# A change to a kernel

A Trainium2 kernel in raw Bass. Each change is traced through the code before it is run; then its result is given, and at the end why.

## The inputs

From the reference program:

~~~python
D_MODEL = 1024
BATCH = 1
SEQ = 256
DEPTH = 2
N_MIXERS = 2
MLA_HEADS = 8
MLA_Q_RANK = 384
MLA_KV_RANK = 256
MLA_NOPE_DIM = 128
MLA_ROPE_DIM = 64
MLA_V_DIM = 128
ROPE_THETA = 10000.0
MOBA_HEADS = 8
MOBA_HEAD_DIM = D_MODEL // MOBA_HEADS
MOBA_BLOCK = 256
MOBA_TOP_K = 3
REL_BUCKETS = 32
REL_MAX_DISTANCE = 1024
D_FF = 4 * D_MODEL
Q_BLOCK = 128
RMS_EPS = 1e-6
N_MLA_LAYERS = (DEPTH + 1) // 2
N_MOBA_LAYERS = DEPTH // 2
DEPTH_2 = 1
GRID_W = 64
CTX_LEN = 256
EPS = 1e-6
NA_HEADS = 8
HEAD_DIM = 64
NA_WIDTH = NA_HEADS * HEAD_DIM
NA_ROWS = 8
NA_COLS = 16
SSD_HEADS = 8
SSD_HEAD_DIM = 64
SSD_WIDTH = SSD_HEADS * SSD_HEAD_DIM
SSD_GROUPS = 2
SSD_STATE = 128
SSD_CONV = 3
SSD_CHUNK = 128
GN = SSD_GROUPS * SSD_STATE
XBC_WIDTH = SSD_WIDTH + 2 * GN
MIX_WIDTH = NA_WIDTH + SSD_WIDTH
IN_WIDTH = 3 * NA_WIDTH + SSD_WIDTH + XBC_WIDTH + 2 * SSD_HEADS
D_FF_2 = 2816
FFN_CONV = 3
_drawn_inputs = setup_inputs
def setup_inputs(seed=0):
    out = dict(first_inputs(seed))
    for name, value in second_inputs(seed + 1).items():
        if name != "x":
            out[name + "_2"] = value
    return out
def setup_inputs(seed=0):
    import zlib
    import numpy as np
    out = dict(_drawn_inputs(seed))
    spreads = {}
    factors = {'mla_q_a_norm': 5.154,
     'mla_kv_a_norm': 3.461,
     'mla_q_nope_norm': 5.835,
     'mla_q_rope_norm': 8.0,
     'mla_k_nope_norm': 7.248,
     'mla_k_rope_norm': 8.0,
     'moba_q_norm': 8.0,
     'moba_k_norm': 8.0,
     'ctx_2': 5.284,
     'ada_b_2': 4.563,
     'norm1_w_2': 3.671,
     'rpb_2': 8.0,
     'ssd_conv_b_2': 57.518,
     'a_log_2': 3.469,
     'ssd_d_2': 64.0,
     'ssd_norm_w_2': 5.502,
     'norm2_w_2': 3.37,
     'ffn_conv_b_2': 35.345}
    for name, (base, spread) in spreads.items():
        noise = np.random.default_rng([zlib.crc32(name.encode()), seed]).standard_normal(out[name].shape)
        drawn = base * np.exp(spread * noise) if base else spread * noise
        out[name] = __import__('jax').numpy.asarray(drawn.astype(out[name].dtype))
    for name, factor in factors.items():
        out[name] = (out[name] * factor).astype(out[name].dtype)
    return out
~~~

## The kernel

This version passes the check below. Parts that the changes do not touch are left out, as marked.

~~~python
import math
from contextlib import ExitStack
import numpy as np
import concourse.bass as bass
from concourse import mybir
F32 = mybir.dt.float32
F32R = mybir.dt.float32r
I32 = mybir.dt.int32
ALU = mybir.AluOpType
ACT = mybir.ActivationFunctionType
AX = mybir.AxisListType
P = 128
T = 256
D = 1024
# ... lines 15 to 20 left out
NA = 512
# ... lines 22 to 36 left out
        out[name] = at
        at += n
    out[None] = at
    return out
# ... lines 41 to 48 stand in the diff
        seq += [(0, s + 1)] if s + 1 < steps else []
        seq.append((1, s))
    return seq
SMALL = [("t5a", 6), ("h0", 4), ("t5b", 18), ("cT", 3), ("kpe", 1), ("qn", 4), ("qp", 2), ("kn", 4), ("att0", 24), ("m0", 4), ("d0", 4),
         ("h1", 4), ("q1", 4), ("k1", 4), ("att1", 24), ("m1", 4), ("d1", 4), ("hx", 4), ("dtrow", 1),
         ("cum", 1), ("cumcol", 1), ("later", 1), ("xsrow", 5), ("state", 2), ("cb", 2),
         ("nq", 2), ("nk", 2), ("na", 32), ("seg", 8), ("yoff", 4), ("yT", 2), ("m2", 4), ("d2", 4)]
def plan():
# ... lines 57 to 62 left out
    for name, n, units, group in GEMMS:
# ... lines 64 to 82 left out
        unit += units
        if name == "mlp0":
            first_unit["ada0"] = unit
            unit += 3
# ... lines 87 to 93 stand in the diff
MLPS = {"mlp0": "d0", "mlp1": "d1"}
GC, GU, RELEASED, SU = plan()
ROOTS = [(0, 2), (2, 8), (8, 40), (40, 48), (48, 56), (0, 2), (0, 2), (8, 40), (0, 2), (0, 2), (0, 2), (0, 2), (0, 2), (0, 2)]
HI0 = dict(h0=0, cT=4, m0=7, h1=11, m1=15, hc=19, hx=23, yT=27, m2=29)
LO = dict(h0=4, m0=8, h1=28, m1=32, hc=52, hx=56, m2=60)
# ... lines 99 to 104 stand in the diff
        seq.append(("P", h))
        if h + 3 < H:
            seq.append(("S", h + 3))
        seq.append(("O", h))
# ... lines 109 to 128 left out
def program(nc, weights, x_in, ctx_in, cols_in, rows_in, consts_in, select_in, pos_col_in, t5_pos_in, t5_cols_in, rpb_in, gates_dram,
            final_dram, t5_dram, out):
    with ExitStack() as stack:
# ... lines 132 to 146 left out
        stat = sbuf("stat", [P, 384])
# ... lines 148 to 174 left out
        xn = view(work, 4096, 2, D)
# ... lines 176 to 193 left out
        nv = view(arena, 2048, 2, NA)
        ncv = view(arena, 3072, 2, NA)
# ... lines 196 to 227 left out
        def act_pair(which, k, a, n):
            return tuple(acts[:, which, p, k * T + a:k * T + a + n] for p in range(2))
# ... lines 230 to 236 left out
        gemm_ready, down_used = sem("gemm_ready"), sem("chunk_used")
# ... lines 238 to 240 left out
        act_hi, act_lo = sem("activation_hi_ready"), sem("activation_lo_ready")
# ... lines 242 to 250 left out
        x_normed = [sem(f"x_normed{t}") for t in range(2)]
# ... lines 252 to 267 left out
        def gbank(u):
            return ps[u % 4]
        def sbank(u):
            return ps[4 + u % 4]
        def gemm_out(eng, u, i=None):
            eng.wait_ge(gemm_ready, u + 1 if i is None else 4 * i + (u + 1))
        def gemm_gone(eng, u):
            eng.wait_ge(gemm_free[u % 4], u // 4 + 1)
# ... lines 276 to 294 left out
        def released(eng, c, i=None, per=0):
            kind, value = RELEASED[c]
            semaphore = {"gemm": gemm_ready, "down": down_used, "small": small_ready}[kind]
# ... lines 298 to 303 left out
        CHUNKS = GC["glu"] + KF2
        def quarters_of(n):
            return att[:, 2048 + 512 * n:2560 + 512 * n].rearrange("p (a b) -> p a b", a=4)
        def place(name, n):
            return (4 * (n // 2), n % 2) if name in RAW else (4 * (n % 2), n // 2)
        def tokens_of(which, part_, k, t):
            return acts[:, which, part_, :].rearrange("p (k n) -> p k n", n=T)[:, k:k + 4, t * P:(t + 1) * P]
        block = stack.enter_context(nc.Block())
        @block.sync
        def _(sp):
# ... lines 314 to 340 left out
            for j in range(3):
                load("mlp1", j)
            sp.wait_ge(gemm_ready, GU["mlp1"])
            sp.dma_start(ctx, ctx_in).then_inc(ctx_in_sb, 16)
# ... lines 345 to 351 stand in the diff
            small_out(sp, SU["nk"] + 1)
            sp.dma_start(select, select_in).then_inc(select_in_sb, 16)
            load("out", 2)
            load("out", 3)
            load("glu", 0)
            load("glu", 1)
            sp.wait_ge(gemm_ready, GU["out"])
# ... lines 359 to 367 left out
            load("glu", 2)
            load_down(1)
            load("glu", 3)
            with sp.Fori(0, 4) as i:
                for step in range(2, 6):
                    load_down(step, i)
                    load("glu", step + 2, i, 4)
            load_down(18)
            load("glu", 20)
            load_down(19)
            load("glu", 21)
            load_down(20)
            load_down(21)
            for t in range(2):
                sp.wait_ge(out_ready, t + 1)
                sp.dma_start(out[:, t, :], xn[:, t, :]).then_inc(stored, 16)
            sp.wait_ge(stored, 32)
        @block.gpsimd
        def _(pool):
# ... lines 387 to 397 left out
            pool.wait_ge(act_lo, LO["m0"])
# ... lines 399 to 425 left out
        def _(pe):
# ... lines 427 to 429 left out
            def gemm_start(u, i=None):
                if u >= 4:
                    pe.wait_ge(gemm_free[u % 4], u // 4 if i is None else i + u // 4)
            def weights_in(c, i=None, pitch=0):
                pe.wait_ge(lo_ready, c + 1 if i is None else pitch * i + (c + 1))
            def slot(c, kts, width):
                return tuple(split[:, c % 2, p, 0:kts * width].rearrange("p (k n) -> p k n", k=kts) for p in range(2))
            def product(out_, a, b, first, last):
                pe.matmul(out_, a[0], b[0], start=first, stop=False)
                pe.matmul(out_, a[0], b[1], start=False, stop=False)
                return pe.matmul(out_, a[1], b[0], start=False, stop=last)
            def flip(u, pieces, large=False):
                (gemm_start if large else small_start)(u)
                for at, src in pieces:
                    k, m = src.shape[0], src.shape[1]
                    ins = pe.transpose((gbank if large else sbank)(u)[0:m, at:at + k], src, ident[0:k, 0:k])
                ins.then_inc(gemm_ready if large else small_ready, 1)
            def rows_to_cols(name, norm=0):
                for t in range(2):
                    if norm:
                        pe.wait_ge(x_normed[t], norm)
# ... lines 451 to 459 left out
            def rows_units(c, u, kts, width, piece, lhs, group=1, i=None, pitch=0, between=None):
                pieces = range(0, width, piece)
                for g in range(group):
                    weights_in(c + g, i, pitch)
                    w = slot(c + g, kts, width)
                    for m, a in enumerate(pieces):
                        for t in range(len(lhs)):
# ... lines 467 to 473 left out
                            if g == group - 1:
                                ins.then_inc(gemm_ready, 1)
                    if g < group - 1:
                        ins.then_inc(down_used, 1)
# ... lines 478 to 486 left out
            def rows_gemm(name, chunks, kts, width, piece, lhs, group=1):
                per = len(lhs) * (width // piece)
                for j in range(0, chunks, group):
                    rows_units(GC[name] + j, GU[name] + per * (j // group), kts, width, piece, lhs, group)
            def rows_of(which, kts=0):
                return [lambda k, t=t: act_pair(which, kts + k, t * P, P) for t in range(2)]
            def cols_unit(c, u, feats, which, i=None, pitch=0, start_=True):
# ... lines 494 to 499 left out
                ins.then_inc(gemm_ready, 1)
            def first_up(c, u, name):
                w = slot(c, KD, 256)
                gemm_start(u)
                for k0 in (0, 4):
                    pe.wait_ge(act_lo, LO[name] - 2 + k0 // 2)
# ... lines 506 to 509 left out
                ins.then_inc(gemm_ready, 1)
            def mlp(name, norm, steps, tiles, turns, after=None, then=None):
# ... lines 512 to 519 left out
                def down(n, s, i=None):
                    weights_in(c0 + n, i, 8)
                    pe.wait_ge(act_lo, LO0[name] + s + 1 if i is None else 4 * i + (LO0[name] + s + 1))
# ... lines 523 to 536 left out
                    if i is not None or s < steps - 1:
                        ins.then_inc(down_used, 1)
# ... lines 539 to 580 left out
            pe.wait_ge(act_lo, LO["h0"])
# ... lines 582 to 591 left out
            rows_gemm("mla_uq", 4, 3, 384, 384, rows_of(1))
            rows_gemm("mla_ukv", 2, 2, 1024, 512, rows_of(1, 3))
# ... lines 594 to 599 left out
            for n in range(2):
                flip(SU["qp"] + n, [(T * a + P * t, xn[:, t, (2 * n + a) * P:(2 * n + a + 1) * P])
# ... lines 602 to 621 left out
            def modulation(layer, n):
                u = GU[f"ada{layer}"]
                if n == 29:
# ... lines 625 to 627 left out
                    gemm_start(u)
                    m = 0
                    for chunk in ((6, 7, 8, 9) if layer else (0, 1, 2, 3, 12, 13, 14, 15)):
                        for f in range(4):
                            ins = pe.matmul(gbank(u)[:, m:m + 1], part[:, chunk, f * P:(f + 1) * P],
                                            const("ones", 0, 1), start=True, stop=True)
                            m += 1
                    ins.then_inc(gemm_ready, 1)
                    for g, chunk in enumerate((10, 11) if layer else (4, 5)):
                        gemm_start(u + 1 + g)
                        pe.matmul(gbank(u + 1 + g)[:, :], const("ones"), part[:, chunk, :], start=True, stop=True)\
                            .then_inc(gemm_ready, 1)
            mlp("mlp0", "m0", 16, 2, 3, lambda n: modulation(0, n), "h1")
            pe.wait_ge(act_lo, LO["h1"] - 2)
            with pe.Fori(0, 3) as i:
                for j in range(2):
                    rows_units(GC["qkv"] + 2 * j, GU["qkv"] + 2 * j, 4, 512, 512, rows_of(0), 2, i, 4,
                               between=lambda: pe.wait_ge(act_lo, LO["h1"]))
# ... lines 646 to 660 left out
            def modulation_and_context(n):
                modulation(1, n)
                if n == 30:
                    pe.wait_ge(normed, 4)
                    for t in range(2):
                        for half in range(2):
# ... lines 667 to 674 stand in the diff
            gemm_start(u)
            w = slot(c, KD, 16)
            for n in range(2):
                for k in range(KD):
                    ins = product(gbank(u)[0:16, T * n:T * n + T], tuple(p[:, k, :] for p in w),
                                  act_pair(n, k, 0, T), k == 0, k == KD - 1)
            ins.then_inc(gemm_ready, 1)
            for j in range(2):
                weights_in(GC["xs"] + j)
                for f in range(2):
                    cols_unit(GC["xs"] + j, GU["xs"] + 2 * j + f, (f, f), (0, 1))
                if j == 0:
                    gemm_gone(pe, GU["dt"])
# ... lines 688 to 692 left out
            weights_in(GC["bc"])
            for f in range(2):
                cols_unit(GC["bc"], GU["bc"] + f, (f, f), (0, 1))
            weights_in(GC["bc"] + 1)
            for f in range(2):
                cols_unit(GC["bc"] + 1, GU["bc"] + 2 + f, (f,), (0,))
            rows_gemm("q", 2, 4, 512, 512, both[:2], 2)
            for j in range(2):
                c, u = GC["k"] + j, GU["k"] + 3 * j
# ... lines 702 to 708 stand in the diff
            small_start(u)
            b = sbank(u)
            pe.matmul(b[0:16, 0:T], dA(0), const("upto"), start=True, stop=False)
            pe.matmul(b[0:16, P:T], dA(1), const("upto", 0, P), start=False, stop=True)
# ... lines 713 to 762 left out
            for u in (GU["k"] + 2, GU["k"] + 5):
                gemm_gone(pe, u)
            for u in range(GU["v"], GU["v"] + 4):
                gemm_gone(pe, u)
            for kind, i in seq_w:
# ... lines 768 to 778 left out
                else:
# ... lines 780 to 783 left out
                    if i % 2 == 0:
                        gemm_start(u)
                    pt = view(att, 2048 + 1024 * (i % 2), 4, T)
                    for k in range(4):
                        val = (nv if k < 2 else ncv)[:, k % 2, i * 64:(i + 1) * 64]
                        ins = pe.matmul(gbank(u)[a:a + 64, 0:T], val, pt[:, k, :], start=k == 0, stop=k == 3)
                    if i % 2:
                        ins.then_inc(gemm_ready, 1)
# ... lines 792 to 804 left out
            for u in (yu, yu + 1):
                gemm_start(u)
            for h in range(H):
                pe.wait_ge(w_mat, h + 1)
                wm = Wm[:, h % 2, :]
                for t, parts in enumerate(([(0, 0), (384, 0), (512, 1)], [(128, 0), (256, 1), (640, 1)])):
# ... lines 811 to 813 left out
                    if h == H - 1:
                        ins.then_inc(gemm_ready, 1)
# ... lines 816 to 839 left out
            pe.wait_ge(act_lo, LO["m2"])
# ... lines 841 to 844 left out
            def down(s, i=None):
                pe.wait_ge(act_lo, LO0["glu"] + s + 1 if i is None else 4 * i + (LO0["glu"] + s + 1))
# ... lines 847 to 868 left out
        def _(act):
# ... lines 870 to 875 left out
            def copy(out_, in_, scale=None):
                if scale is None:
                    return act.activation(out_, in_, ACT.Copy)
                return act.activation(out_, in_, ACT.Copy, scale=scale)
            def split_hi(c, i=None, pitch=0):
# ... lines 881 to 883 left out
                copy(split[:, c % 2, 0, 0:n], raw[:, c % 2, 0:n]).then_inc(hi_ready, 1)
            def used(c, i=None, pitch=0):
                per = {"gemm": 4, "down": pitch // 2}.get(RELEASED[c][0], 0)
                released(act, c, i, per)
                if c + 2 < CHUNKS:
                    split_hi(c + 2, i, pitch)
            def empty(u, dst, n=512, scale=None, a=0):
                gemm_out(act, u)
                src = gbank(u)[:, a:a + n]
                copy(dst, src, scale).then_inc(gemm_free[u % 4], 1)
            def small_empty(u, dst, n=512, scale=None):
                small_out(act, u)
                copy(dst, sbank(u)[:, 0:n], scale).then_inc(small_free[u % 4], 1)
# ... lines 897 to 900 left out
            def pair_empty(u, dst, scale=None):
                small_out(act, u)
                copy(dst, halves(u), scale).then_inc(small_free[u % 4], 1)
            def cols_hi(name, which=0, ns=range(4)):
                for n in ns:
                    k, t = place(name, n)
                    if which:
                        gemm_gone(act, GU[name] + n)
                    else:
                        small_gone(act, SU[name] + n)
                    copy(tokens_of(which, 0, k, t), quarters_of(n)).then_inc(act_hi, 1)
            def x_squares(units, ns, small=False, gated=None):
                for n in ns:
                    if gated is None:
                        (small_gone if small else gemm_gone)(act, units + n)
                    else:
                        act.wait_ge(x_added, gated + n + 1)
                    t, a = n % 2, 512 * (n // 2)
                    act.activation(xn[:, t, a:a + 512], x[:, t, a:a + 512], ACT.Square,
                                   accum_out=stat[:, 72 + n:73 + n]).then_inc(x_sq, 1)
            def norm_second_tile(root):
                act.wait_ge(roots_ready, root)
                copy(xn[:, 1, :], x[:, 1, :], stat[:, 1:2]).then_inc(x_normed[1], 1)
# ... lines 924 to 986 left out
            for n, fs in enumerate((2, 2, 1)):
# ... lines 988 to 992 left out
                ins.then_inc(act_hi, 1)
# ... lines 994 to 996 left out
            for name, dst, each, per in (("mla_uq", q0, 192, 2), ("mla_ukv", kv, 256, 4)):
                for m in range(8):
# ... lines 999 to 1008 left out
                    copy(dst[:, t, 2 * each * p:2 * each * (p + 1)], gbank(u)[:, 0:2 * each])\
# ... lines 1010 to 1020 left out
            def causal_attention(name, count):
# ... lines 1022 to 1033 left out
                def head_out(h):
                    u = SU[name] + unit_c[("O", h)]
                    small_out(act, u)
                    copy(acts[:, 1, 0, h * T:(h + 1) * T], sbank(u)[:, 0:T]).then_inc(out_hi, 1)
# ... lines 1038 to 1049 left out
            def all_used(name, n):
                for j in range(n):
                    used(GC[name] + j)
            def square_relu(name, beside=None, peel=0):
                def hidden(s, i=None):
                    u = GU[name] + s
                    act.activation(relu_t[:, s % 2, :], gbank(u)[:, :], ACT.Relu).then_inc(gemm_free[u % 4], 1)
# ... lines 1057 to 1063 left out
                    copy(hi, square_t[:, s % 2, :]).then_inc(hidden_hi, 1)
                mlp(name, 16, 3, hidden, beside, peel)
            project_and_cols("mla_o", "m0")
            def ctx_products(n, i=None):
# ... lines 1068 to 1073 left out
                for kk in range(4):
                    k = 4 * (j % 2) + kk
                    ins = copy(ctx_term(j, kk), att[:, 2048 * (j % 2) + 512 * kk:2048 * (j % 2) + 512 * (kk + 1)],
# ... lines 1077 to 1080 left out
            cols_hi("h1", 0, range(2))
            used(GC["mlp0"] + 31)
            cols_hi("h1", 0, range(2, 4))
            x_squares(SU["d0"], range(4), True)
            act.wait_ge(roots_ready, 7)
            c0, u0 = GC["qkv"], GU["qkv"]
            with act.Fori(0, 2) as i:
                for j in range(4):
                    used(c0 + j, i, 4)
                    for m in range(j - 1, j + 1) if j % 2 else ():
# ... lines 1091 to 1093 left out
                        act.activation(att[:, 512 * (m % 2):512 * (m % 2) + 512], gbank(u)[:, :], ACT.Square,
                                       scale=stat[:, m % 2:m % 2 + 1]).then_inc(sq_ready, 1)
                        copy(qkv[:, m % 2, bass.ds(i * 1024 + 512 * (m // 2), 512)], gbank(u)[:, :],
                             stat[:, m % 2:m % 2 + 1])\
                            .then_inc(gemm_free[u % 4], 1)
            for j in range(4):
                used(c0 + 8 + j)
                for m in range(j - 1, j + 1) if j % 2 else ():
                    empty(u0 + 8 + m, qkv[:, m % 2, 2048 + 512 * (m // 2):2560 + 512 * (m // 2)],
                          scale=stat[:, m % 2:m % 2 + 1])
            for n in range(4):
                pair_empty(SU["q1"] + n, pair(q1T, n), col("moba_q"))
            for n in range(4):
                pair_empty(SU["k1"] + n, pair(k1T, n), col("moba_k"))
# ... lines 1108 to 1118 stand in the diff
            def softplus():
                act.wait_ge(sp_abs, 1)
                act.activation(tmp(2), tmp(1), ACT.Exp, scale=-1.0).then_inc(sp_exp, 1)
# ... lines 1122 to 1125 left out
            for j in range(4):
                if j == 1:
                    softplus()
                used(GC["xs"] + j)
                for n in (2 * j, 2 * j + 1):
                    u, y, m = conv_units[n]
                    gemm_out(act, u)
                    act.activation(y, gbank(u)[:, 0:m], ACT.Identity, scale=col("conv_w", 3 * n + 1, 1),
                                   bias=col("conv_b", n, 1)).then_inc(conv_mid, 1)
                for n in (2 * j, 2 * j + 1):
                    u, y, m = conv_units[n]
                    gemm_gone(act, u)
                    act.activation(y, y, ACT.Silu).then_inc(conv_act, 1)
            all_used("q", 2)
            for j in range(2):
# ... lines 1141 to 1143 left out
                copy(nkT[:, 2 * j:2 * j + 2, T:2 * T], gbank(u)[:, :].rearrange("p (a b) -> p a b", a=2))\
                    .then_inc(gemm_free[u % 4], 1)
            all_used("z", 2)
            for t in range(2):
# ... lines 1148 to 1156 stand in the diff
            small_out(act, u)
            act.activation(tmp(7), sbank(u)[:, 0:64], ACT.Exp).then_inc(small_free[u % 4], 1)
            for n in range(5):
                dst = (xsr[:, 0], xsr[:, 1], cxsr[:, 0], cxsr[:, 1], Bcr[:, :, :, :].rearrange("p a b c -> p (a b c)"))[n]
# ... lines 1161 to 1167 left out
            def pair_out(p):
                gemm_out(act, GU["na_o"] + p)
                copy(acts[:, 1, 0, p * T:(p + 1) * T], gbank(GU["na_o"] + p)[:, 0:T]).then_inc(out_hi, 1)
            for i in range(2 * H + 1):
# ... lines 1172 to 1177 left out
                if i:
# ... lines 1179 to 1181 left out
                    copy(view(att, 2048 + 1024 * (h % 2), 4, T)[:, :, t * P:(t + 1) * P], halves(u, 4, P))\
# ... lines 1183 to 1189 left out
            for n in range(2):
                u = SU["yT"] + n
                small_out(act, u)
                for a in range(2):
                    k = 4 + 2 * n + a
                    ins = copy(acts[:, 1, 0, k * T:(k + 1) * T], sbank(u)[:, T * a:T * (a + 1)],
                               col("ssd_norm", 2 * n + a, 1))
                ins.then_inc(act_hi, 1)
            project_to_x("out", 0)
            norm_second_tile(13)
            cols_hi("m2")
            used(GC["out"] + 3)
            def glu(s, i=None):
                u, b, k = GU["glu"] + s, s % 2, 0 if i is None else i
                w = cols[:, bass.ds(12 * k + (CA["fconv_w"] + 3 * s + 1), 1)]
                bb = cols[:, bass.ds(4 * k + (CA["fconv_b"] + s), 1)]
                released(act, GC["glu"] + s, i, 4)
                act.activation(gact[:, b, :], gbank(u)[:, 0:T], ACT.Identity, scale=w, bias=bb).then_inc(glu_mid, 1)
                if s + 2 < KF2:
                    split_hi(GC["glu"] + s + 2, i, 4)
# ... lines 1210 to 1212 left out
                copy(acts[:, 1, 0, 512 * b:512 * b + T], prod_t[:, b, :]).then_inc(hidden_hi, 1)
# ... lines 1214 to 1216 left out
                copy(split_down[:, 0, :], raw_down[:, b, :]).then_inc(down_hi, 1)
            glu(0)
            with act.Fori(0, 4) as i:
                for s in range(1, 5):
                    glu(s, i)
            for s in range(17, KF2):
                glu(s)
            x_squares(SU["d2"], range(4), gated=4)
        @block.vector
        def _(v):
# ... lines 1227 to 1251 left out
                    v.tensor_scalar(dst[:, t, :], src[:, t, :], stat[:, t:t + 1], None, ALU.mult).then_inc(normed, 1)
            def means_of_x(norm):
                v.wait_ge(x_sq, 4 * norm)
# ... lines 1255 to 1262 stand in the diff
                step(v.tensor_tensor(stat[:, 4:6], stat[:, 0:2], stat[:, 0:2], ALU.mult))
                settle()
            def norm_x(norm):
                sum_squares_of_x(norm)
                v.tensor_scalar(xn[:, 0, :], x[:, 0, :], stat[:, 0:1], None, ALU.mult).then_inc(x_normed[0], 1)
            def split_lo(c, i=None, pitch=0):
                v.wait_ge(hi_ready, c + 1 if i is None else pitch * i + (c + 1))
                n = chunk_width(c)
                v.tensor_tensor(split[:, c % 2, 1, 0:n], raw[:, c % 2, 0:n], split[:, c % 2, 0, 0:n].bitcast(F32),
                                ALU.subtract).then_inc(lo_ready, 1)
            def used(c, i=None, pitch=0):
                if c + 2 < CHUNKS:
                    split_lo(c + 2, i, pitch)
            def all_used(name, n):
                for j in range(n):
                    used(GC[name] + j)
            def cols_scale(name, n, gain, shift=None, large=False):
                u, (k, _) = (GU if large else SU)[name] + n, place(name, n)
                free = (gemm_free if large else small_free)[u % 4]
                dst = quarters_of(n)
                (gemm_out if large else small_out)(v, u)
                src = (gbank if large else sbank)(u)[:, :].rearrange("p (a b) -> p a b", a=4)
# ... lines 1285 to 1291 left out
            def cols_lo(name, n, which=0):
                k, t = place(name, n)
                v.wait_ge(act_hi, HI0[name] + n + 1)
                v.tensor_tensor(tokens_of(which, 1, k, t), quarters_of(n), tokens_of(which, 0, k, t).bitcast(F32),
                                ALU.subtract).then_inc(act_lo, 1)
                if n == 3:
                    v.wait_ge(act_lo, LO[name])
            def cols_out(name, gain, shift=None):
                for n in range(5):
                    if n < 4:
                        cols_scale(name, n, gain, shift)
                    if n:
                        cols_lo(name, n - 1)
            def scaled_lo(name, n, k0, tiles, gain, hi):
                u = SU[name] + n
                v.wait_ge(act_hi, hi)
                for a in range(tiles):
                    at = (k0 + a) * T
                    ins = v.scalar_tensor_tensor(acts[:, 1, 1, at:at + T], sbank(u)[:, a * T:(a + 1) * T],
                                                 gain[:, a:a + 1], acts[:, 1, 0, at:at + T].bitcast(F32),
                                                 ALU.mult, ALU.subtract)
# ... lines 1313 to 1321 left out
            def add_units(units, ns, small=False, gate=None):
                free, bank = (small_free, sbank) if small else (gemm_free, gbank)
                for n in ns:
# ... lines 1325 to 1333 left out
                for n in ns:
                    (small_gone if small else gemm_gone)(v, units + n)
                if gate is not None:
                    for n in ns:
# ... lines 1338 to 1340 left out
                    v.wait_ge(x_added, 4 * gate + max(ns) + 1)
# ... lines 1342 to 1347 left out
            def project_and_cols(name, to, gain):
# ... lines 1349 to 1355 left out
                for n in range(2):
                    cols_lo(to, n)
# ... lines 1358 to 1360 left out
                for n in range(2, 4):
                    cols_lo(to, n)
# ... lines 1363 to 1573 left out
            def square_relu(name):
                def hidden(s, i=None):
# ... lines 1576 to 1581 left out
                    v.tensor_tensor(acts[:, 1, 1, 512 * b:512 * b + 512], square_t[:, b, :],
                                    acts[:, 1, 0, 512 * b:512 * b + 512].bitcast(F32), ALU.subtract)\
                        .then_inc(act_lo, 1)
# ... lines 1585 to 1610 left out
            def gate_out(u, g):
                gemm_out(v, u)
                dst = gates[:, g // 2, 512 * (g % 2):512 * (g % 2) + 512]
                v.tensor_tensor(dst, gbank(u)[:, :], dst, ALU.add).then_inc(gemm_free[u % 4], 1)
            def modulation(layer, n):
# ... lines 1616 to 1619 left out
                if layer == 0:
                    step(v.tensor_tensor(adac[:, 0:16], gbank(u)[:, 0:16], col("ada_cols", 0, 16), ALU.add))
                    v.tensor_tensor(adac[:, 32:48], gbank(u)[:, 16:32], col("ada_cols", 0, 16), ALU.add)\
                        .then_inc(gemm_free[u % 4], 1)
                else:
                    v.tensor_tensor(adac[:, 16:32], gbank(u)[:, 0:16], col("ada_cols", 16, 16), ALU.add)\
                        .then_inc(gemm_free[u % 4], 1)
                settle()
                gemm_gone(v, u)
# ... lines 1629 to 1643 left out
            cols_lo("h1", 0)
            add_scaled(SU["d0"] + 3, 3)
            cols_lo("h1", 1)
            for n in range(2, 4):
                cols_scale("h1", n, gain)
            for n in range(2, 4):
                cols_lo("h1", n)
# ... lines 1651 to 1663 left out
            for u in range(8):
                gemm_gone(v, GU["qkv"] + u)
# ... lines 1666 to 1674 left out
            v.wait_ge(t5_bias_in, 64)
            causal_attention("att1", 1.0 / math.sqrt(P), lambda h: bias[:, 384 * h:384 * h + 384], H)
            project_and_cols("moba_o", "m1", col("mlp_norm", 8, 8))
            means_of_x(3)
# ... lines 1679 to 1702 stand in the diff
            u = GU["dt"]
            gemm_out(v, u)
            v.tensor_copy(cum, gbank(u)[0:16, :]).then_inc(gemm_free[u % 4], 1)
            conv_units = [(GU["xs"] + f, xsT[:, f, :], 2) for f in range(4)] \
                + [(GU["bc"] + g, BT[:, g, :], 2) for g in range(2)] + [(GU["bc"] + 2 + g, CT[:, g, :], 1) for g in range(2)]
            def outer_taps(n):
                u, y, m = conv_units[n]
                if n % 2 == 0:
                    used(GC["xs"] + n // 2)
                v.wait_ge(conv_mid, n + 1)
                y = y.rearrange("p (a b) -> p a b", a=m)
                src = gbank(u)[:, 0:m * T].rearrange("p (a b) -> p a b", a=m)
# ... lines 1715 to 1737 left out
            for op, b in ((ALU.subtract, lz), (ALU.mult, mk), (ALU.add, lz)):
# ... lines 1739 to 1750 left out
            for n, (u, t, at, heads_) in enumerate(rotated):
                if n == 0:
                    all_used("q", 2)
# ... lines 1754 to 1756 left out
                src = gbank(u)[:, 0:64 * heads_].rearrange("p (h d) -> p h d", d=64)
# ... lines 1758 to 1766 left out
                gemm_gone(v, u)
                dst = nqk[:, t, at:at + 64 * heads_].rearrange("p (h d) -> p h d", d=64)
                step(v.tensor_tensor(dst[:, :, 0:32], tm[0], tm[1], ALU.subtract))
                ins = v.tensor_tensor(dst[:, :, 32:64], tm[2], tm[3], ALU.add)
                if n == len(rotated) - 1:
                    ins.then_inc(nqk_ready, 1)
                else:
# ... lines 1774 to 1780 stand in the diff
            u = SU["cumcol"]
            small_out(v, u)
            v.tensor_copy(stat[:, 256:320], sbank(u)[:, 0:64]).then_inc(small_free[u % 4], 1)
# ... lines 1784 to 1826 left out
            def pair_lo(p):
                u = GU["na_o"] + p
                v.wait_ge(out_hi, 2 * H + p + 1)
                v.tensor_tensor(acts[:, 1, 1, p * T:(p + 1) * T], gbank(u)[:, 0:T],
                                acts[:, 1, 0, p * T:(p + 1) * T].bitcast(F32), ALU.subtract)\
# ... lines 1832 to 1841 left out
            def decay(h):
# ... lines 1843 to 1846 left out
                for n, (a, e, src, t) in enumerate(parts):
                    c = 256 + 16 * t + h if n < 2 else 256 + 32 + 16 * t + 8 + h
                    ins = v.tensor_scalar(E[:, h % 2, a:e], sbank(u)[:, src:src + e - a], stat[:, c:c + 1], 0.0,
                                          ALU.subtract, ALU.min)
# ... lines 1851 to 1882 left out
            for t in range(2):
                u = GU["y"] + t
                gemm_out(v, u)
                v.tensor_tensor(yrow[:, t, :], gbank(u)[:, :], yrow[:, t, :], ALU.add).then_inc(gemm_free[u % 4], 1)
# ... lines 1887 to 1909 left out
            for n in range(2):
                scaled_lo("yT", n, 4 + 2 * n, 2, col("ssd_norm", 2 * n, 2), HI0["yT"] + n + 1)
            project_to_x("out", 0)
            norm_x(5)
            cols_out("m2", adac[:, 56:64], adac[:, 16:24])
            used(GC["out"] + 3)
            def glu(s, i=None):
                u, b, k = GU["glu"] + s, s % 2, 0 if i is None else i
                v.wait_ge(glu_mid, 4 * k + (s + 1))
                for tap in (0, 2):
                    w = cols[:, bass.ds(12 * k + (CA["fconv_w"] + 3 * s + tap), 1)]
                    y = gact[:, b, 1:T] if tap == 0 else gact[:, b, 0:T - 1]
                    src = gbank(u)[:, 0:T - 1] if tap == 0 else gbank(u)[:, 1:T]
# ... lines 1923 to 1929 left out
                if s + 2 < KF2:
                    split_lo(GC["glu"] + s + 2, i, 4)
                v.wait_ge(glu_act, 4 * k + (s + 1))
                v.tensor_tensor(prod_t[:, b, :], gbank(u)[:, T:2 * T], gact[:, b, :], ALU.mult)\
                    .then_inc(gemm_free[u % 4], 1)
                v.wait_ge(hidden_hi, 4 * k + (HID0["glu"] + s + 1))
                v.tensor_tensor(acts[:, 1, 1, 512 * b:512 * b + T], prod_t[:, b, :],
                                acts[:, 1, 0, 512 * b:512 * b + T].bitcast(F32), ALU.subtract).then_inc(act_lo, 1)
                v.wait_ge(down_hi, 4 * k + (s + 1))
                v.tensor_tensor(split_down[:, 1, :], raw_down[:, b, :], split_down[:, 0, :].bitcast(F32), ALU.subtract)\
                    .then_inc(down_lo, 1)
            glu(0)
            with v.Fori(0, 4) as i:
                st.enter(i, 4)
                for s in range(1, 5):
                    glu(s, i)
            st.leave(4)
            for s in range(17, KF2):
                glu(s)
            add_units(SU["d2"], range(4), small=True, gate=1)
            sum_squares_of_x(6)
            v.wait_ge(final_in, 16)
            for t in range(2):
                v.scalar_tensor_tensor(xn[:, t, :], x[:, t, :], stat[:, t:t + 1], final, ALU.mult, ALU.mult)\
# ... lines 1954 to 1985 left out
def kernel(**inputs):
# ... lines 1987 to 1989 left out
    def chunks(w, kts, width):
        k, n = w.shape
        w = w.reshape(k // (P * kts), kts, P, n // width, width)
        return np.ascontiguousarray(w.transpose(3, 0, 2, 1, 4).reshape(-1, P, kts * width))
    w2 = g["w_in_2"][0]
    up, nf = g["ffn_w_up_2"][0], FF2 // P
    glu_up = np.concatenate([chunks(up[:, :FF2], KD, P).reshape(nf, P, KD, P),
                             chunks(up[:, FF2:], KD, P).reshape(nf, P, KD, P)], 3).reshape(nf, P, SLOT)
    def mlp(layer):
        parts = (chunks(g["mlp_w_in"][layer], KD, 256), chunks(g["mlp_w_out"][layer], 2, D))
        return np.stack([parts[down][step] for down, step in alternate(FF // 256)])
    ada = g["ada_w_2"][0].reshape(2, 4, P, 12, 512).transpose(3, 0, 2, 1, 4).reshape(24, P, 2048)
    weights = {
        "mla_in": chunks(g["mla_w_in"][0], 4, 352), "mla_uq": chunks(g["mla_w_uq"][0], 3, 384),
        "mla_ukv": chunks(g["mla_w_ukv"][0], 2, 1024), "mla_o": chunks(g["mla_w_o"][0], 4, 512),
        "mlp0": mlp(0), "qkv": chunks(g["moba_w_qkv"][0], 4, 512), "moba_o": chunks(g["moba_w_o"][0], 4, 512),
# ... lines 2006 to 2012 stand in the diff
        return a.reshape(-1, P).T
    ada_b = g["ada_b_2"][0].reshape(6, D)
    col = {
        "attn_norm": tiles(g["attn_norm"]), "mlp_norm": tiles(g["mlp_norm"]),
# ... lines 2017 to 2039 left out
    rpb_l = np.empty((2, 64, 2, H, 4, 64), np.float32)
# ... lines 2041 to 2045 left out
    t5_pos = np.empty((4, BUCKETS, 448), np.int32)
# ... lines 2047 to 2058 left out
    rows_tiled = lambda a: np.ascontiguousarray(a.reshape(2, P, D).transpose(1, 0, 2))
    data = {
        "x": rows_tiled(g["x"][0]), "ctx": rows_tiled(g["ctx_2"][0]),
        "cols": np.ascontiguousarray(np.concatenate([col[k] for k in COLS], 1)),
        "rows": np.concatenate([row[k].reshape(-1) for k in ROWS])[None],
        "consts": consts, "select": select,
        "pos_col": np.ascontiguousarray(g["positions"].reshape(2, P).T), "t5_pos": t5_pos.reshape(P, 448),
        "t5_cols": t5_cols.reshape(P, 66),
        "rpb": np.ascontiguousarray(rpb_l.reshape(P, 4096)),
        "gates": np.ascontiguousarray(ada_b[[2, 5]].reshape(1, 2 * D)), "final": g["final_norm_w_2"].reshape(1, D),
# ... lines 2069 to 2083 left out
    return np.ascontiguousarray(got.reshape(P, 2, D).transpose(1, 0, 2).reshape(1, T, D))
~~~

## The check

Each version is built for the chip and then run in the instruction-level simulator with its race detector on. The run must end, and the outputs must be finite and agree with the reference within bounds. A version can fail by a data race, a semaphore race, a deadlock, NaN or inf, wrong values, a read of memory that it has not written, or a refusal by the build. The simulator fills memory that was never written with NaN and refuses most reads of bytes that still belong to an earlier tile. The race detector takes semaphore waits and drains, with what follows from them, as order. Queue order serves between TensorE's matmuls and transposes, except in the row-tile case below; on another engine it does not order a compute instruction's write after an earlier compute instruction's read, whatever the distance. It also counts as data races, when nothing orders them, two engines on one PSUM bank and 32-partition quadrant, reads included; two matmuls from different row tiles of one tiling mode into one bank and quadrant; and two Pool instructions in which different Q7 cores both read or both write the same 16 partitions, the cores being counted from each operand's start partition. A wait on an engine's compute instruction covers its earlier compute instructions. Most reads of SBUF or PSUM bytes last written under another tensor's name are refused, padding included.

## Change 1, to the kernel above

~~~diff
--- before.py
+++ after.py
@@ -41,8 +41,8 @@
 CA, RA, KA = starts(COLS), starts(ROWS), starts(CONSTS)
 GEMMS = [("mla_in", 4, 4, 2), ("mla_uq", 4, 8, 1), ("mla_ukv", 2, 8, 1), ("mla_o", 4, 4, 2), ("mlp0", 32, 16, 1),
          ("qkv", 12, 12, 2), ("moba_o", 4, 4, 2), ("mlp1", 32, 16, 1),
-         ("dt", 1, 1, 1), ("xs", 2, 4, 1), ("bc", 2, 4, 1), ("q", 2, 2, 2), ("k", 2, 6, 1), ("z", 2, 2, 2),
-         ("v", 2, 4, 2), ("out", 4, 4, 2), ("glu", 22, 22, 1)]
+         ("v", 2, 4, 2), ("dt", 1, 1, 1), ("xs", 2, 4, 1), ("bc", 2, 4, 1), ("q", 2, 2, 2), ("k", 2, 6, 1), ("z", 2, 2, 2),
+         ("out", 4, 4, 2), ("glu", 22, 22, 1)]
 def alternate(steps):
     seq = [(0, 0), (0, 1), (1, 0)]
     for s in range(1, steps):
@@ -87,7 +87,7 @@
         if name == "mlp1":
             first_unit["ada1"], first_unit["hc"] = unit, unit + 3
             unit += 7
-        if name == "v":
+        if name == "z":
             first_unit["na_o"], first_unit["y"] = unit, unit + 4
             unit += 6
     return first_chunk, first_unit, released, small
@@ -99,6 +99,7 @@
 LO0 = dict(mlp0=8, mlp1=32, glu=60)
 HID0 = dict(mlp0=0, mlp1=16, glu=32)
 RAW = ("m0", "h1", "m1")
+HC_ORDER = (1, 3, 0, 2)
 def causal_order():
     seq = [("S", 0), ("S", 1), ("S", 2)]
     for h in range(H):
@@ -345,7 +346,7 @@
             load_mlp("mlp1", 3, 3)
             sp.wait_ge(ada_used, 24)
             sp.dma_start(bias[:, :], rpb_in).then_inc(rpb_loaded, 16)
-            for name in ("dt", "xs", "bc", "q", "k", "z", "v"):
+            for name in ("v", "dt", "xs", "bc", "q", "k", "z"):
                 load_all(name)
             load("out", 0)
             load("out", 1)
@@ -667,8 +668,29 @@
                             flip(GU["hc"] + 2 * t + half,
                                  [(P * f, ctx[:, t, (4 * half + f) * P:(4 * half + f + 1) * P]) for f in range(4)], True)
             mlp("mlp1", "m1", 16, 2, 3, modulation_and_context)
+            def values(c, which):
+                for t in range(2):
+                    n = GU["v"] + t + (0 if which else 2)
+                    if c == 0:
+                        gemm_start(n)
+                    for k in range(4):
+                        ins = product(gbank(n)[:, :], act_pair(which, 4 * (1 - c) + k, t * P, P),
+                                      tuple(p[:, k, :] for p in slot(GC["v"] + c, 4, 512)),
+                                      c == 0 and k == 0, c == 1 and k == 3)
+                    if c:
+                        ins.then_inc(gemm_ready, 1)
+                if c == 0 and not which:
+                    ins.then_inc(down_used, 1)
+            weights_in(GC["v"])
+            pe.wait_ge(act_lo, LO["hc"] - 2)
+            values(0, 1)
             rows_to_cols("hx", 1)
+            weights_in(GC["v"] + 1)
+            pe.wait_ge(act_lo, LO["hc"])
+            values(1, 1)
             pe.wait_ge(act_lo, LO["hx"])
+            values(0, 0)
+            values(1, 0)
             both = rows_of(0) + rows_of(1)
             c, u = GC["dt"], GU["dt"]
             weights_in(c)
@@ -702,7 +724,6 @@
                 rows_units(c, u, KD, 256, 256, both[:2])
                 cols_unit(c, u + 2, (0, 1), (1, 1))
             rows_gemm("z", 2, 4, 512, 512, both[:2], 2)
-            rows_gemm("v", 2, 4, 512, 512, both, 2)
             pe.wait_ge(dA_ready, 1)
             dA = lambda t: stat[:, 160 + 16 * t:176 + 16 * t]
             u = SU["cum"]
@@ -1108,11 +1129,22 @@
             causal_attention("att1", H)
             project_and_cols("moba_o", "m1")
             square_relu("mlp1")
-            x_squares(SU["d1"], range(4), True)
-            cols_hi("hc", 1)
+            def context_hi(ns):
+                for n in ns:
+                    gemm_gone(act, GU["hc"] + n)
+                    copy(tokens_of(1, 0, 4 * (n % 2), n // 2), quarters_of(n)).then_inc(act_hi, 1)
+            context_hi(HC_ORDER[:2])
+            x_squares(SU["d1"], range(3), True)
+            used(GC["mlp1"] + 31)
+            x_squares(SU["d1"], (3,), True)
+            context_hi(HC_ORDER[2:])
             norm_second_tile(11)
+            for t in range(2):
+                empty(GU["v"] + t, ncv[:, t, :])
             cols_hi("hx")
-            used(GC["mlp1"] + 31)
+            all_used("v", 2)
+            for t in range(2):
+                empty(GU["v"] + 2 + t, nv[:, t, :])
             conv_units = [(GU["xs"] + f, xsT[:, f, :], 512) for f in range(4)] \
                 + [(GU["bc"] + g, BT[:, g, :], 512) for g in range(2)] \
                 + [(GU["bc"] + 2 + g, CT[:, g, :], 256) for g in range(2)]
@@ -1148,9 +1180,6 @@
                 u = GU["z"] + t
                 gemm_out(act, u)
                 act.activation(sz[:, t, :], gbank(u)[:, :], ACT.Silu).then_inc(gemm_free[u % 4], 1)
-            all_used("v", 2)
-            for m in range(4):
-                empty(GU["v"] + m, (nv if m < 2 else ncv)[:, m % 2, :])
             small_gone(act, SU["cumcol"])
             act.activation(stat[:, 320:384], stat[:, 256:320], ACT.Exp).then_inc(ecum_ready, 1)
             u = SU["later"]
@@ -1255,8 +1284,10 @@
                 step(v.tensor_tensor(stat[:, 0:2], stat[:, 72:74], stat[:, 74:76], ALU.add))
                 settle()
                 means_of(0, [(2, D)])
-            def sum_squares_of_x(norm):
+            def sum_squares_of_x(norm, beside=None):
                 means_of_x(norm)
+                if beside:
+                    beside()
                 v.wait_ge(roots_ready, len(roots))
             def squared_root(root):
                 v.wait_ge(roots_ready, root)
@@ -1679,24 +1710,32 @@
             squared_root(9)
             v.wait_ge(ctx_in_sb, 16)
             norm_rows(ctx, ctx, xn)
+            def context_lo(ms):
+                for m in ms:
+                    n = HC_ORDER[m]
+                    v.wait_ge(act_hi, HI0["hc"] + m + 1)
+                    v.tensor_tensor(tokens_of(1, 1, 4 * (n % 2), n // 2), quarters_of(n),
+                                    tokens_of(1, 0, 4 * (n % 2), n // 2).bitcast(F32), ALU.subtract).then_inc(act_lo, 1)
+            sum_squares_of_x(4, lambda: used(GC["mlp1"] + 31))
+            v.tensor_scalar(xn[:, 0, :], x[:, 0, :], stat[:, 0:1], None, ALU.mult).then_inc(x_normed[0], 1)
             def modulation_and_context(n):
                 modulation(1, n)
                 if n == 30:
                     for m in range(4):
                         cols_scale("hc", m, adac[:, 64:72], adac[:, 32:40], True)
+                    context_lo((0, 1))
             mlp("mlp1", 16, 3, 12, square_relu("mlp1"), lambda n, i=None: ada_half(1, n, i), after=modulation_and_context)
             for n in range(4):
                 add_scaled(SU["d1"] + n, n)
             for n in range(4):
                 small_gone(v, SU["d1"] + n)
-            norm_x(4)
-            for n in range(4):
-                cols_lo("hc", n, 1)
+            context_lo((2, 3))
             for layer in range(2):
                 for g in range(2):
                     gemm_gone(v, GU[f"ada{layer}"] + 1 + g)
+            v.wait_ge(act_lo, LO["hc"])
             cols_out("hx", adac[:, 48:56], adac[:, 0:8])
-            used(GC["mlp1"] + 31)
+            all_used("v", 2)
             z_, az, ez, uz, lz, se, mk = (tmp(k) for k in range(7))
             dt = stat[:, 96:160]
             used(GC["dt"])
@@ -1774,7 +1813,6 @@
                     step(ins)
             settle()
             all_used("z", 2)
-            all_used("v", 2)
             u = SU["cum"]
             small_out(v, u)
             v.tensor_copy(cum, sbank(u)[0:16, :]).then_inc(small_free[u % 4], 1)
@@ -2006,7 +2044,7 @@
         "mlp1": mlp(1), "ada": np.ascontiguousarray(ada), "dt": chunks(w2[:, 3072:], 8, 16),
         "xs": chunks(w2[:, 2048:2560], 8, 256), "bc": chunks(w2[:, 2560:3072], 8, 256),
         "q": chunks(w2[:, 0:512], 4, 512), "k": chunks(w2[:, 512:1024], 8, 256),
-        "v": chunks(w2[:, 1024:1536], 4, 512), "z": chunks(w2[:, 1536:2048], 4, 512),
+        "v": np.ascontiguousarray(chunks(w2[:, 1024:1536], 4, 512)[::-1]), "z": chunks(w2[:, 1536:2048], 4, 512),
         "out": chunks(g["w_out_2"][0], 4, 512), "glu": glu_up, "glu_down": chunks(g["ffn_w_down_2"][0], 1, D),
     }
     def tiles(a):
~~~

### Trace

1. Inventory, in diff order.
 - GEMMS: "v" moves ahead of "dt". This shifts GC/GU of v, dt, xs, bc, q, k and z, and the bank `u % 4` and slot `c % 2` of each.
 - plan: the na_o and y units are hung on "z", now the last name before "out".
 - `HC_ORDER = (1, 3, 0, 2)` is new.
 - sync: the load order becomes v, dt, xs, bc, q, k, z.
 - tensor engine: a `values` helper with four calls, and new waits on lo_ready and act_lo. It touches gemm_ready, down_used, acts[:, 1] and acts[:, 0]. The old `rows_gemm("v", ...)` is removed.
 - scalar engine, first: `context_hi` replaces `cols_hi("hc", 1)`. x_squares of d1 is split 3 + 1 around `used(GC["mlp1"] + 31)`. ncv and nv are emptied early.
 - scalar engine, second: the old emptying of v is removed.
 - vector engine, first: `sum_squares_of_x` gets `beside`.
 - vector engine, second: `context_lo` is new. `sum_squares_of_x(4, ...)` and the xn multiply move. `norm_x(4)`, the hc `cols_lo` loop and `used(GC["mlp1"] + 31)` go; a wait on LO["hc"] and `all_used("v", 2)` come.
 - vector engine, third: the late `all_used("v", 2)` goes.
 - host: the v chunks are reversed.

2. Chunk order of v. `[::-1]` puts k tiles 4..7 into chunk 0 and 0..3 into chunk 1. `values(c, which)` reads `act_pair(which, 4 * (1 - c) + k, ...)`: c = 0 gives k 4..7, c = 1 gives 0..3. Operand and weights agree.

3. Which context quarters feed chunk 0? `tokens_of(1, 0, 4 * (n % 2), n // 2)` for n = 1, 3 fills k 4..7 for token tiles 0 and 1. Two act_lo increments then give LO["hc"] - 2 = 50, from a base of 48 after sixteen mlp1 hidden steps (LO0 32 + 16). The wait `pe.wait_ge(act_lo, LO["hc"] - 2)` before `values(0, 1)` therefore covers just those two quarters, and LO["hc"] = 52 before `values(1, 1)` covers the others.

4. Units of v. With which = 1, n = GU["v"] + t, emptied to `ncv[:, t, :]`; with which = 0, n = GU["v"] + 2 + t, emptied to `nv`. Context goes to ncv and x to nv, as the later reader `(nv if k < 2 else ncv)` wants. Each unit starts with `c == 0 and k == 0` and stops with `c == 1 and k == 3`, and the two open groups sit in different banks because u and u + 1 differ mod 4. The clearing by the first matmul stays inside one bank, as the Trainium skill's page "PSUM — Partial Sum Buffer" states. gemm_ready is raised in unit order, t = 0 then 1, for each half.

5. Release of v chunk 0. down_used rises once, in `values(0, 0)` after t = 1, and group 2 still has that chunk released by one such increment. The first use, `values(0, 1)`, precedes it on the same queue, and its matmuls complete in order. This holds.

6. Now the vector engine's order. After the patch the program text runs:
 `norm_rows(ctx, ctx, xn)`
 `def context_lo(ms)`
 `sum_squares_of_x(4, lambda: used(GC["mlp1"] + 31))`
 `v.tensor_scalar(xn[:, 0, :], x[:, 0, :], ...)`
 `def modulation_and_context(n)`
 `mlp("mlp1", 16, 3, 12, square_relu("mlp1"), ...)`
 `for n in range(4): add_scaled(SU["d1"] + n, n)`
 The two definitions issue nothing. The call of `sum_squares_of_x(4, ...)` is a plain statement, not inside a function, so it is issued before the whole of mlp1. Before the change, `norm_x(4)` stood after the d1 additions.

7. What does that call wait for? `sum_squares_of_x` begins with `means_of_x(norm)`, which begins with `v.wait_ge(x_sq, 4 * norm)`, here x_sq >= 16. x_sq rises by one for each n in x_squares. The norms in program order are mla_o (1), d0 (2), moba_o (3, `means_of_x(3)` right after `project_and_cols("moba_o", ...)`), d1 (4), out (5) and d2 (6). Before d1 the count is 12; values 13 to 16 come from `x_squares(SU["d1"], range(3), True)` and `x_squares(SU["d1"], (3,), True)`.

8. Could those four increments come without the vector engine moving on? On the scalar engine x_squares of d1 has small=True and gated None, so each n first runs `small_gone(act, SU["d1"] + n)`. That waits for the small bank of d1 unit n to be freed. The passing text adds those units to x with `add_scaled(SU["d1"] + n, n)` on the vector engine, followed there by `small_gone(v, ...)`. That line now stands behind the blocked wait. The free increment inside add_scaled is in left-out lines, but no printed line on another engine empties the d1 units.

9. A second closure of the same loop, independent of add_scaled. x_squares of d1 also follows `square_relu("mlp1")` on the scalar engine's in-order stream. Its hidden steps read mlp1 GEMM units, which the tensor engine produces after `weights_in`, a wait on lo_ready. lo_ready is raised by `split_lo` on the vector engine, reached for the mlp1 chunks through the vector `mlp("mlp1", ...)`, again behind the wait. The down step also waits act_lo, from the vector hidden of the same mlp. So the tensor engine cannot finish mlp1, the d1 units never become ready, and the scalar engine stops inside square_relu.

10. Might the `beside` lambda break the circle? It runs `used(GC["mlp1"] + 31)`, i.e. `split_lo` for chunk GC["mlp1"] + 33, only after `means_of_x` has returned. The x_sq wait comes first, so it cannot help; besides, that chunk belongs to v and its hi_ready lies behind the scalar engine's later `used`.

11. Remaining places, briefly. `context_lo((0, 1))` sits at n == 30, after the last hidden step (0, 15) at n = 29 by the `alternate` order, and waits act_hi 20 and 21 from `context_hi`, after square_relu on the scalar engine. Whether the scalar engine can leave square_relu by then depends on left-out lines. `v.wait_ge(act_lo, LO["hc"])` before `cols_out("hx", ...)` is met by the vector engine's own increments. sync's v loads are reached in the new GEMMS order. These are never reached in time to matter.

12. Weighing. The circle is: vector waits x_sq >= 16; the scalar increments 13 to 16 wait for d1 to be freed and for mlp1 to run; both need vector instructions issued after the wait. Each engine's stream is in order, so it holds on every schedule. The run is forecast to stop with the vector engine on x_sq, before any output is stored and before the reordered v work starts.

Verdict before the run: it deadlocks (chance of passing: 3 in 100).

### Result

The version deadlocked.

~~~text
DeadlockException: Deadlock detected!
simulate(): machine quiescent with 14 timeline(s) still parked — deadlock:
  Core 0: DVE waits for ACT, ACT waits for PE, PE waits for DVE.
  The program has branches, so an instruction said to be still to come may never run.
  Core 0: DVE is stuck at I-7092 (TensorTensor, kernel.py:1284): x_squares_summed (Sem145) is 12 and must be >= 16. ACT I-5777 (Activation, kernel.py:940) would add 1, but comes 64 instructions after I-5655, where ACT is stuck; 11 more instructions would add to it.
  Core 0: ACT is stuck at I-
~~~

## Trying a fix

Steps 6 to 9 found this fault. DVE, at I-7092, is the wait for x_sq of 16 in `means_of_x(4)`, issued ahead of mlp1; the count stays 12. ACT, at I-5655, stands 64 instructions before its next increment. The printed message breaks off there.

~~~diff
--- before.py
+++ after.py
@@ -1717,6 +1717,4 @@
                     v.tensor_tensor(tokens_of(1, 1, 4 * (n % 2), n // 2), quarters_of(n),
                                     tokens_of(1, 0, 4 * (n % 2), n // 2).bitcast(F32), ALU.subtract).then_inc(act_lo, 1)
-            sum_squares_of_x(4, lambda: used(GC["mlp1"] + 31))
-            v.tensor_scalar(xn[:, 0, :], x[:, 0, :], stat[:, 0:1], None, ALU.mult).then_inc(x_normed[0], 1)
             def modulation_and_context(n):
                 modulation(1, n)
@@ -1730,4 +1728,6 @@
             for n in range(4):
                 small_gone(v, SU["d1"] + n)
+            sum_squares_of_x(4, lambda: used(GC["mlp1"] + 31))
+            v.tensor_scalar(xn[:, 0, :], x[:, 0, :], stat[:, 0:1], None, ALU.mult).then_inc(x_normed[0], 1)
             context_lo((2, 3))
             for layer in range(2):
~~~

After the d1 additions, x_sq can reach 16: the scalar engine splits chunk 33 before its last square, so `beside` finds hi_ready too. The root order stays ctx, then d1. The first context quarters fill columns from 1024 on, clear of the hidden halves. The main risk is the early writing of `ncv` and `nv` in `arena`, whose other views are left out. A pass is likely, though no run has yet reached the reordered v work. Chance of passing: 86 in 100.

The patched version passed the check.

The run confirms that the circle is gone and that the early writing of `ncv` and `nv`, which the forecast feared, passes the check; the patched version was not run on a chip. The patch cures the fault: it adds no wait and moves two statements, keeping `beside` and the early v work. It gives up only the early place of the norm. No other printed place needs mending.

## Why change 1 failed

The deciding rule is that an engine issues nothing past an unmet wait in its own stream, which the message's counting of instructions behind the stuck one shows. Before the change, `norm_x(4)` stood after the `add_scaled` and `small_gone` loops on d1, which protected it. A chip would be harmed too: the Trainium skill's page "Debugging Trainium Hangs" lists an unsatisfiable set of semaphore waits as a cause.

The trace in hindsight. The verdict before the run was right. Steps 6 to 9 decided it: the statement-level call, the wait for 16, and the increments that need mlp1. The reported 12 confirms step 7's count, and the one increment named plus "11 more" makes twelve outstanding, four each for d1, out and d2.

Step 1 has one false claim: that the reorder shifts "the bank `u % 4` and slot `c % 2` of each". From dt to z the shift is 4 units and 2 chunks, so bank and slot stay. Only v changes them, moving back 19 units and 11 chunks.

Step 9 is too wide where it has `split_lo` reached for the mlp1 chunks through the vector `mlp`. `used(c)` splits chunk c + 2, so mlp1's first two chunks fall to the `used` calls of moba_o's last two chunks. The step's conclusion stands, because the tensor engine's down step waits on act_lo, which the vector engine's hidden step raises behind the blocked wait. The reported circle, ACT on PE and PE on DVE, is the one of step 9; ACT stops before it reaches the `small_gone` of step 8.

Step 8 rested partly on the unseen body of `add_scaled`, and step 9 on the unseen vector `mlp`. Step 11's doubt, whether the scalar engine can leave square_relu in time for `context_lo((0, 1))` at n == 30, is closed: the patched version keeps that line and passed.

To carry over. When work that waits is moved earlier on one engine, check for each of its waits that enough increments can come without instructions that the same engine issues only after that wait; count the semaphore's value at the new place.
